# A change to a kernel

A Trainium2 kernel in raw Bass. Each change is traced through the code before it is run; then its result is given, and at the end why.

## The inputs

From the reference program:

~~~python
D_MODEL = 1024
BATCH = 1
SEQ = 256
DEPTH = 2
CTX_LEN = 256
GRID_W = 64
N_BRANCH = 3
BRANCH_W = D_MODEL // 2
RET_HEADS = 4
RET_DK = BRANCH_W // RET_HEADS
DIFF_HEADS = 4
DIFF_DV = BRANCH_W // DIFF_HEADS
DIFF_DQK = DIFF_DV // 2
MLP_GROUPS = 4
MLP_GW = BRANCH_W // MLP_GROUPS
CHUNK = 128
RET_CHUNK = 128
Q_BLOCK = 128
ROPE_BASE = 10000.0
EPS = 1e-6
KV_SIZES = (BRANCH_W, BRANCH_W, BRANCH_W, BRANCH_W)
REST_SIZES = (BRANCH_W,) * 7 + (N_BRANCH * D_MODEL,)
IN_SIZES = KV_SIZES + REST_SIZES
KV_COLS = 4 * BRANCH_W
IN_COLS = KV_COLS + 7 * BRANCH_W + N_BRANCH * D_MODEL
HEAD_DIM = 64
SB_HEADS = 8
FOX_HEADS = 8
DSA_HEADS = 8
DSA_KV_HEADS = 2
DSA_GROUP = DSA_HEADS // DSA_KV_HEADS
IDX_HEADS = 4
IDX_DIM = 64
BRANCH_WIDTH = SB_HEADS * HEAD_DIM
D_FF = 4 * D_MODEL
ROPE_THETA = 500000.0
ROT_DIM = HEAD_DIM // 4
TOPK_MAX = 256
NORM_EPS = 1e-6
COL_TOTAL = sum(COL_SIZES)
COL_SPLITS = tuple(sum(COL_SIZES[:i + 1]) for i in range(len(COL_SIZES) - 1))
def setup_inputs(seed=0):
    out = dict(first_inputs(seed))
    for name, value in second_inputs(seed + 1).items():
        if name != "x":
            out[name + "_2"] = value
    return out
def setup_inputs(seed=0):
    import zlib
    import numpy as np
    out = dict(_drawn_inputs(seed))
    spreads = {}
    factors = {'diff_lambda_k': 4.013, 'g_mix_2': 2.68, 'g_final_2': 2.712}
    for name, (base, spread) in spreads.items():
        noise = np.random.default_rng([zlib.crc32(name.encode()), seed]).standard_normal(out[name].shape)
        drawn = base * np.exp(spread * noise) if base else spread * noise
        out[name] = jnp.asarray(drawn.astype(out[name].dtype))
    for name, factor in factors.items():
        out[name] = (out[name] * factor).astype(out[name].dtype)
    return out
~~~

## The kernel

This version passes the check below. Parts that the changes do not touch are left out, as marked.

~~~python
import math
from contextlib import ExitStack, contextmanager
import numpy as np
import concourse.bass as bass
from concourse import mybir
F32, F32R, BF16, I32 = mybir.dt.float32, mybir.dt.float32r, mybir.dt.bfloat16, mybir.dt.int32
ACT, ALU, AX = mybir.ActivationFunctionType, mybir.AluOpType, mybir.AxisListType
P = 128
D = 1024
S = 256
TT = S // P
KT = D // P
CH = 512
SLAB_K = 2
MODZ, MODW, MODN = 8, 3, 256
SLOTS = 4
DEPTH = 2
W = 512
# ... lines 19 to 33 left out
RK, RV, DKc, DV, RQ, RG, DQ, DG, MU, MV, MG = (i * W for i in range(11))
# ... lines 35 to 37 left out
    def __call__(self, sem, n=1):
# ... lines 39 to 53 left out
def constants():
    p = np.arange(P)
    tok = np.arange(S, dtype=np.float32)
    rows, cols = (np.arange(S) // 64).astype(np.float32), (np.arange(S) % 64).astype(np.float32)
# ... lines 58 to 61 left out
        both = np.stack([np.cos(ang), np.sin(ang)], axis=1).astype(np.float32)
# ... lines 63 to 73 left out
    parts = dict(
        ident=np.eye(P, dtype=np.float32), pick=pick.reshape(P, -1), rope_r=angles(DK1), rope_d=angles(DH), reach=reach,
# ... lines 76 to 89 left out
def packs(inp, parts, half):
# ... lines 91 to 98 left out
    return dict(cond=cond, small=np.concatenate(small, axis=1), stage=np.concatenate(stage, axis=1),
                const=np.concatenate(list(parts.values()), axis=1), pos=by_part(inp["positions_2"][0]))
def build(nc, g, out):
    sizes = {k: v.shape[1] for k, v in constants()[0].items()}
    place = {"at": (nc.sbuf_base + 31) // 32 * 32}
    def sb_at(name, shape, dt, offset):
        return nc.alloc_sbuf_tensor_at(name, shape, dt, offset=offset)
    def sb(name, shape, dt=F32):
# ... lines 107 to 111 left out
    with ExitStack() as ctx:
        def sem(name):
            return ctx.enter_context(nc.semaphore(name))
        raw = sb("raw", [P, SLOTS, SLAB_K, CH])
        whi = sb("whi", [P, SLOTS, SLAB_K, CH], F32R)
        wlo = sb("wlo", [P, SLOTS, SLAB_K, CH], F32R)
# ... lines 118 to 124 left out
        dist_parts = [[sb_at("dist0", [P, 3, TT * S], F32, zb + 32768)],
                      [sb_at(f"dist1_{n}", [P, 2 - n, TT * S], F32, zb + at) for n, at in enumerate((16384, 38912))]]
        dists = [[part[:, a] for part in parts for a in range(part.shape[1])] for parts in dist_parts]
        wsins = [sb_at(f"wsin{n}", [P, 4, P], F32, zb + at) for n, at in enumerate((40960, 20480))]
        gate_row = sb_at("gate_row", [P, D], F32, zb + 32768)
        frelu = sb_at("frelu", [P, TT, CH], F32, zb)
        gfin = sb_at("gfin", [P, D], F32, zb + 24576)
        hparts = sb("hparts", [P, 2, KT, S], F32R)
        hhi, hlo = hparts[:, 0], hparts[:, 1]
        tb = place["at"]
        tT = sb("tT", [P, 4, H1, S])
        rtmp = sb("rtmp", [P, 4, W])
        stage = sb_at("stage", [P, 3 * P + 8 * DH], F32, place["rtmp"])
        dq = stage[:, 3 * P:3 * P + 4 * DH].rearrange("p (a n) -> p a n", a=4)
        dk = stage[:, 3 * P + 4 * DH:].rearrange("p (a n) -> p a n", a=4)
        decay = sb("decay", [P, H1, TT * S])
        hctx = [[sb_at(f"hctx{q}_{n}", [P, 2, S], F32R, zb + (n * 11 * W + at) * 4) for q, at in enumerate((RG, DG))] for n in range(2)]
# ... lines 142 to 147 stand in the diff
        uhi_last = sb_at("uhi_last", [P, 4, S], F32R, tb + 16384)
        ulo_last = sb_at("ulo_last", [P, 4, S], F32R, tb + 20480)
        uhi = sb_at("uhi", [P, 4, S], F32R, tb + 8192)
        ulo = sb_at("ulo", [P, 4, S], F32R, tb + 12288)
        o = sb("o", [P, 3, TT, W])
        junk = sb_at("junk", [P, D], F32, place["o"])
        normed = sb_at("normed", [P, TT, D], F32, place["o"] + D * 4)
# ... lines 155 to 175 left out
        modT = sb("modT", [P, 2, KT, 2])
        wsT = sb("wsT", [P, 4, P])
        const = sb("const", [P, sum(sizes.values())])
# ... lines 179 to 181 left out
        ident, later, every, upto = cst["ident"], cst["later"], cst["every"], cst["upto"]
# ... lines 183 to 230 left out
        assert place["at"] <= nc.sbuf_usable_end, (place["at"], nc.sbuf_usable_end)
        g_banks = ctx.enter_context(nc.psum_tensor("G", [P, 4, CH], F32))
        a_banks = ctx.enter_context(nc.psum_tensor("A", [P, 4, CH], F32))
        G = [g_banks[:, i] for i in range(4)]
        A = [a_banks[:, i] for i in range(4)]
        HB = [A[2], A[3], G[2], G[3]]
        HB_EDGE = [A[2], A[3], A[2], A[3]]
        HB_OUT = [A[0], A[1], A[2], A[3]]
        PAIR = [a_banks[:, 0:2], g_banks[:, 2:4]]
        OUT = [A[2], A[3]]
        STATE_BANKS = {0: [A[3], A[1]], 2: [A[2], A[3]]}
        UP = [[G[0], G[1]], [A[0], A[1]]]
# ... lines 243 to 248 left out
        cond_in, consts_in, params_in, ctx_in, x_in = (sem(n) for n in ("cond_in", "consts_in", "params_in", "ctx_in", "x_in"))
        ident_in, stage_in = sem("ident_in"), sem("stage_in")
        tables_in, gains_in, final_in = sem("tables_in"), sem("gains_in"), sem("final_in")
        modz_full = [sem(f"modz_full{i}") for i in range(MODZ)]
        modw_full = [sem(f"modw_full{i}") for i in range(MODW)]
        mod_used, mod_copied = sem("mod_used"), sem("mod_copied")
        gate_ready = sem("gate_ready")
        modw_used, rows_turned, rows_summed = sem("modw_used"), sem("rows_turned"), sem("rows_summed")
# ... lines 257 to 262 stand in the diff
        lg_exp, lg_ready, lam_dot, lam_exp = sem("lg_exp"), sem("lg_ready"), sem("lam_dot"), sem("lam_exp")
        ang_ready, sin_ready = sem("ang_ready"), sem("sin_ready")
        projected, evacuated, out_projected, out_evacuated = (sem(n) for n in (
            "projected", "evacuated", "out_projected", "out_evacuated"))
# ... lines 267 to 270 left out
        rms_ready, norm_ready, h_turned, h_high, h_split = (sem(n) for n in (
            "rms_ready", "norm_ready", "h_turned", "h_high", "h_split"))
# ... lines 273 to 302 left out
        N_FIRST = sizes["ident"] + sizes["pick"]
        LAYER_SLABS = 15 * SLOTS + 12 + 8 + 8 * 8
        slabs = 3 * (17 * SLOTS + 12 + 8) + 4 * SLOTS + DEPTH * LAYER_SLABS
# ... lines 306 to 323 left out
        def _(sp):
            w = Tally(sp)
            def slab(mat, row, col, slot, n=CH):
                sp.wait_ge(lo_ready, w(lo_ready))
                src = mat[bass.ds(row, SLAB_K * P), bass.ds(col, n)].rearrange("(k p) n -> p k n", p=P)
                sp.dma_start(raw[:, slot, :, 0:n], src).then_inc(raw_full[slot], 16)
# ... lines 330 to 336 left out
            def mod_slab():
# ... lines 338 to 341 left out
                src = flat["w_mod"][l * D + q * SLAB_K * P:l * D + (q + 1) * SLAB_K * P, c * CH:(c + 1) * CH]
                src = src.rearrange("(k p) n -> p k n", p=P)
                if i < 4 * SLOTS:
                    if i >= MODZ:
                        sp.wait_ge(mod_used, w(mod_used))
                    sp.dma_start(modz[:, i % MODZ], src).then_inc(modz_full[i % MODZ], 16)
                else:
# ... lines 349 to 354 stand in the diff
            def merge(wb, wo, row_b, row_o):
                for u in range(6):
                    for s in range(2):
                        slab(wb, row_b + (u % 3) * W + s * SLAB_K * P, (u // 3) * CH, 2 * (u % 2) + s)
                for s0 in (0, 2):
                    for n in range(D // CH):
                        for s in range(2):
                            slab(wo, row_o + (s0 + s) * SLAB_K * P, n * CH, 2 * n + s)
            for n, (is_x, l, full) in enumerate(PASSES):
                if full:
# ... lines 365 to 370 stand in the diff
                        chunk(flat["w_in"], l * D, MG + W + c * CH)
                else:
                    with w.loop(4, {lo_ready.name: SLOTS}) as i:
# ... lines 374 to 376 left out
            for l in range(DEPTH):
# ... lines 378 to 393 left out
            for t in range(TT):
                for c in range(D // CH):
                    cols = slice(c * CH, (c + 1) * CH)
                    if c == 0:
                        sp.wait_ge(out_scaled, w(out_scaled))
                    else:
                        sp.wait_ge(out_ready, w(out_ready))
                    sp.dma_start(out[0][t * P:(t + 1) * P, cols], x[:, t, cols]).then_inc(out_stored, 16)
            sp.wait_ge(out_stored, w(out_stored, 16 * TT * (D // CH)))
        @block.gpsimd
        def _(pool):
            w = Tally(pool)
            pool.memset(wlo[:].bitcast(F32), 0.0).then_inc(lo_ready, SLOTS)
            def low_chunk(n):
                for s in range(SLOTS):
# ... lines 409 to 418 stand in the diff
                low_chunks(LAYER_SLABS // SLOTS - 2 - (1 if l == DEPTH - 1 else 0))
        @block.scalar
        def _(act):
            w = Tally(act)
            def link(ins):
                ins.then_inc(act_step, 1)
                act.wait_ge(act_step, w(act_step))
            def split(slot, n=CH):
                act.wait_ge(raw_full[slot], w(raw_full[slot], 16))
                act.activation(whi[:, slot, :, 0:n], raw[:, slot, :, 0:n], ACT.Copy).then_inc(hi_ready, 1)
            def split_chunk_but_last(n=CH, beside=None):
                for s in range(SLOTS - 1):
                    act.wait_ge(weights_used, w(weights_used))
# ... lines 432 to 434 left out
            def evacuate(p, dst, func, scale=None, n=CH, beside=None):
                split_chunk_but_last(n, beside)
                for t in range(TT):
                    act.wait_ge(projected, w(projected))
                    act.activation(dst[t], G[2 * p + t][:, 0:dst[t].shape[-1]], func, scale=1.0 if scale is None else scale[t])\
                       .then_inc(evacuated, 1)
                split(SLOTS - 1, n)
                if beside is not None:
                    beside(SLOTS - 1)
# ... lines 444 to 447 left out
            def late_slab(n, dst, banks, scale=None, func=ACT.Copy):
                c, s = divmod(n, SLOTS)
                if s < SLOTS - 1:
                    act.wait_ge(weights_used, w(weights_used))
# ... lines 452 to 460 left out
            def columns(dst, c):
                return [dst[:, t, bass.ds(c, CH)] for t in range(TT)]
            def norm(src):
# ... lines 464 to 466 left out
                act.activation(rms[:, 0:TT], ss[:, 0:TT], ACT.Sqrt, bias=eps[:], scale=1.0 / D).then_inc(rms_ready, 1)
            def turned_high(scale, shift, banks=HB, quarters=range(4), high=h_pairs[0]):
                for q in quarters:
                    act.wait_ge(h_turned, w(h_turned))
                    for k in range(2 * q, 2 * q + 2):
                        part = banks[q][:, (k % 2) * S:(k % 2 + 1) * S]
                        if shift is None:
                            ins = act.activation(high[q][:, k % 2], part, ACT.Copy, scale=scale(k))
                        else:
                            ins = act.activation(high[q][:, k % 2], part, ACT.Identity, scale=scale(k), bias=shift(k))
                    ins.then_inc(h_high, 1)
            def stream_high(n, quarters):
                a = 0 if PASSES[n][0] else 1
                turned_high(lambda k: modT[:, 1, k, a:a + 1], lambda k: modT[:, 0, k, a:a + 1], HB if n == 0 else HB_EDGE,
                            quarters, (h_ctx_pairs if n == 2 else h_pairs)[0])
            def copy_turned(dsts, scales):
                for n, (dst, scale) in enumerate(zip(dsts, scales)):
                    act.wait_ge(turned, w(turned))
                    act.activation(dst, A[n % 4][:, 0:dst.shape[-1]], ACT.Copy, scale=scale).then_inc(turned_copied, 1)
            def split_high(dsts, bank=0):
                for n, dst in enumerate(dsts, bank):
                    act.wait_ge(split_turned, w(split_turned))
                    act.activation(dst, A[n % 4][:], ACT.Copy).then_inc(split_hi, 1)
            def two_kt(buf, n=KT):
                return [buf[:, 2 * q:2 * q + 2, :].rearrange("p k s -> p (k s)") for q in range(n // 2)]
            def square_sum(src, t, n):
# ... lines 493 to 495 left out
                if n == 0:
                    act.activation(dev[:, t:t + 1], part, ACT.Identity, scale=1.0 / D, bias=eps[:]).then_inc(dev_ready, 1)
                else:
                    act.wait_ge(dev_ready, w(dev_ready))
                    act.activation(rms[:, t:t + 1], part, ACT.Sqrt, scale=1.0 / D, bias=dev[:, t:t + 1]).then_inc(rms_ready, 1)
            def branch(u):
                act.wait_ge(weights_used, w(weights_used))
# ... lines 503 to 505 left out
            def close_by_column(ready, edge):
                for n in range(D // CH):
                    act.wait_ge(weights_used, w(weights_used))
# ... lines 509 to 513 left out
            def merge(more, in_first, final=False, beside=None, first=0, edge=None):
# ... lines 515 to 520 left out
                for s in range(SLOTS):
                    if s == 2:
                        split_high(two_kt(hhi)[2:4], 2)
                    act.wait_ge(weights_used, w(weights_used))
                    split(s)
                if final:
                    for c in range(D // CH):
                        act.wait_ge(gate_spread, w(gate_spread))
                        act.activation(gate_row[:, c * CH:(c + 1) * CH], A[c][:], ACT.Copy).then_inc(gate_copied, 1)
                    act.activation(rms[:, 15:16], eps[:], ACT.Sqrt)
                if final:
                    for t in range(TT):
                        for n in range(D // CH):
                            if t == TT - 1:
                                act.wait_ge(weights_used, w(weights_used))
# ... lines 536 to 545 left out
                for n in range(D // CH):
                    act.wait_ge(weights_used, w(weights_used))
                    split(2 * n)
                    for t in range(TT):
                        act.wait_ge(projected, w(projected))
                        act.activation(oproj[:, t, n * CH:(n + 1) * CH], G[2 * n + t][:], ACT.Copy).then_inc(out_evacuated, 1)
                    split(2 * n + 1)
            act.dma_start(cx[:], g["ctx"][0].rearrange("(t p) d -> p t d", p=P)).then_inc(ctx_in, 16)
            act.dma_start(const[:, 0:N_FIRST], g["p_const"][:, 0:N_FIRST]).then_inc(ident_in, 16)
            act.dma_start(small[:], g["p_small"]).then_inc(params_in, 16)
# ... lines 556 to 568 stand in the diff
            for n, (is_x, l, full) in enumerate(PASSES):
                if n == 0:
                    act.wait_ge(ctx_in, w(ctx_in, 16))
                    norm(cx)
                    act.wait_ge(lg_ready, w(lg_ready))
                    act.activation(lgt[:, 2], lgt[:, 1], ACT.Exp, scale=-1.0).then_inc(lg_exp, 1)
                    mod_copy(G[0], modrow, 4)
                    split(0)
                    act.wait_ge(modT_ready, w(modT_ready))
                    for s in range(1, SLOTS):
# ... lines 579 to 589 stand in the diff
                    for h in heads:
                        if h >= 2:
                            act.wait_ge(decay_built, w(decay_built))
                        if h == 1 and l == 0:
                            act.wait_ge(wsT_ready, w(wsT_ready))
                        act.activation(A[1 - h % 2][:] if l == 0 else e[:, h % 2, 0], dists[l][0], ACT.Exp, scale=lg[:, l, 0, h:h + 1])
                        act.activation(e[:, h % 2, 1], dists[l][1], ACT.Exp, scale=lg[:, l, 1, h:h + 1]).then_inc(decay_exp, 1)
                if is_x:
                    pass_by(0)
# ... lines 599 to 605 stand in the diff
                            ins = act.activation(reachv[:, a, d], lg[:, l, d], ACT.Exp,
                                                 scale=cst["reach"][:, 2 * a + d:2 * a + d + 1])
                    ins.then_inc(reach_ready, 1)
                heads_dst = [((cdkT[:] if a == 2 and not is_x else tT[:, a])[:, 2 * b:2 * b + 2], DH ** -0.5 if a == 3 else 1.0)
                             for a in range(4) for b in range(2)]
                def copy_heads(g):
                    act.wait_ge(turned, w(turned))
                    dst, scale = heads_dst[g]
                    act.activation(dst.rearrange("p h s -> p (h s)"), A[g % 2][:], ACT.Copy, scale=scale).then_inc(turned_copied, 1)
# ... lines 615 to 631 left out
                def copy_ws():
                    act.wait_ge(ws_turned, w(ws_turned))
                    act.activation(wsT[:].rearrange("p a i -> p (a i)"), A[0][:], ACT.Copy).then_inc(wsT_ready, 1)
# ... lines 635 to 638 left out
                if n == 0:
                    copy_ws()
                    act.wait_ge(lg_ready, w(lg_ready))
                    act.wait_ge(tables_in, w(tables_in, 16 * N_TABLE[l]))
# ... lines 643 to 647 left out
                def copy_states():
                    for b, bank in enumerate(STATE_BANKS[n]):
                        act.wait_ge(state_sum, w(state_sum))
                        act.activation(state[:, 2 * b:2 * b + 2].rearrange("p h d n -> p (h d n)"), bank[:], ACT.Copy,
                                       scale=DK1 ** -0.5).then_inc(state_copied, 1)
# ... lines 653 to 688 left out
                for h in range(H1):
                    for i in range(TT):
                        act.wait_ge(diff_max, w(diff_max))
                        for b in range(2):
                            ins = act.activation(e[:, i, b, 0:nk], A[2 * i + b][:, 0:nk], ACT.Exp,
                                                 bias=nmx[:, i, b:b + 1], accum_out=sums[:, i, b:b + 1])
# ... lines 695 to 701 left out
                    for i in range(TT):
                        act.wait_ge(diff_turned, w(diff_turned))
                        act.activation(aT[:, i, 0:nk], A[2 * i][:, 0:nk], ACT.Copy).then_inc(diff_aT, 1)
                    late_slab(late, late_dst, G[2:4])
                    late += 1
                    for t in range(TT):
                        act.wait_ge(diff_out, w(diff_out))
                        act.activation(o[:, 2, t, h * P:(h + 1) * P], G[t][:, 0:P], ACT.Copy).then_inc(diff_read, 1)
# ... lines 710 to 718 left out
                act.activation(rms[:], ss[:], ACT.Sqrt, bias=eps[:], scale=1.0 / P).then_inc(rms_ready, 1)
# ... lines 720 to 738 left out
                def beside_merge(u):
# ... lines 740 to 745 left out
                    if u == 3 and n == 1:
# ... lines 747 to 750 left out
                        act.wait_ge(tables_in, w(tables_in, 16 * N_TABLE[1]))
                    if u == 5 and n == 1:
                        decays((0, 1), 1)
                act.wait_ge(branches_ready, w(branches_ready, 3))
# ... lines 755 to 761 stand in the diff
                    stream_high(n + 1, (0, 1))
                merge(True, True, n == 3, beside_merge, edge=edge)
                if n < 3:
                    act.wait_ge(out_evacuated, w(out_evacuated, 2 * TT))
            act.wait_ge(x_updated, w(x_updated, 3))
            def gained_high(a, l, quarters):
                turned_high(lambda k: gT[:, a, bass.ds(l, 1), k], None, HB_OUT, quarters)
            def layer(l):
# ... lines 770 to 772 left out
                if l == 0:
                    for q in range(4):
                        act.wait_ge(h_turned, w(h_turned))
                        for k in range(2 * q, 2 * q + 2):
                            ins = act.activation(hhi[:, k, P:S], HB[q][:, k % 2 * P:(k % 2 + 1) * P], ACT.Copy,
                                                 scale=gT[:, 0, bass.ds(l, 1), k])
                        ins.then_inc(h_high, 1)
# ... lines 780 to 783 left out
                scale = [rstd[:, t:t + 1] for t in range(TT)]
# ... lines 785 to 787 left out
                def copy_beside(c, s):
                    for n in BESIDE.get((c, s), ()):
                        dst = t2[:, 2 * n:min(2 * n + 2, 25)].rearrange("p b s -> p (b s)")
                        act.wait_ge(turned, w(turned))
                        act.activation(dst, A[turns["n"] % 4][:, 0:dst.shape[-1]], ACT.Copy,
                                       scale=DH ** -0.5 if n // 2 in (0, 2, 4) else 1.0).then_inc(turned_copied, 1)
                        turns["n"] += 1
                for c, col in enumerate(SECOND):
                    evacuate((c + 1) % 2, [z2[:, t, col:col + CH] for t in range(TT)], ACT.Copy, scale,
                             beside=lambda s, c=c: copy_beside(c, s))
# ... lines 798 to 802 left out
                act.activation(fg[:, 1], fg[:, 1], ACT.Exp, scale=-1.0).then_inc(forget_exp, 1)
                act.wait_ge(forget_exp, w(forget_exp))
                act.activation(fg[:, 1], fg[:, 1], ACT.Ln, bias=one[:]).then_inc(forget_log, 1)
                for n in range(LATE_FIRST):
                    late_slab(n, late_dst, G[0:2], scale)
                def copy_weights(j):
                    act.wait_ge(sm_turned, w(sm_turned))
                    act.activation(tmp[:, j % 2, 1], PAIR[j % 2][:, :, 0:3 * P], ACT.Copy).then_inc(sm_copied, 1)
                def softmax(i):
                    bank = PAIR[i % 2]
                    act.wait_ge(sm_max, w(sm_max))
                    for b in range(2):
                        for t, cols in enumerate((slice(0, P), slice(P, 3 * P))):
                            ins = act.activation(bank[:, b, cols], bank[:, b, cols], ACT.Exp,
                                                 bias=nmx[:, 2 * (i % 2) + t, b:b + 1], accum_out=hsum[:, i % 2, t, b:b + 1])
# ... lines 818 to 882 left out
                def step(j):
                    for s in range(SLOTS - 1):
                        act.wait_ge(weights_used, w(weights_used))
# ... lines 886 to 891 left out
                    else:
                        for n, pair in enumerate(UP_PAIRS):
                            act.wait_ge(up_done, w(up_done))
                            act.activation(frelu[:, n].rearrange("p (b s) -> p b s", b=2), pair[:, :, S:2 * S], ACT.Copy)                               .then_inc(up_copied, 1)
                        split(SLOTS - 1)
                        relu_sum()
                    for s in range(SLOTS):
                        act.wait_ge(weights_used, w(weights_used))
# ... lines 900 to 915 left out
                for t in range(TT):
                    for n in range(D // CH):
                        if t == TT - 1:
                            act.wait_ge(weights_used, w(weights_used))
# ... lines 920 to 923 left out
                    act.activation(x[:, t, 0:CH], frelu[:, t], ACT.Copy, scale=rstd[:, t:t + 1]).then_inc(out_scaled, 1)
# ... lines 925 to 927 left out
        def _(dve):
            w = Tally(dve)
            def link(ins):
                ins.then_inc(dve_step, 1)
                dve.wait_ge(dve_step, w(dve_step))
            def norm(src):
                dve.wait_ge(rms_ready, w(rms_ready))
                link(dve.reciprocal(rstd[:, 0:TT], rms[:, 0:TT]))
                for t in range(TT):
                    dve.tensor_scalar(normed[:, t], src[:, t], rstd[:, t:t + 1], None, ALU.mult).then_inc(norm_ready, 1)
# ... lines 938 to 949 stand in the diff
                        link(ins)
                        both = banks[q].rearrange("p (k s) -> p k s", k=2)
                        ins = dve.tensor_tensor(low, both, high.bitcast(F32), ALU.subtract)
                    else:
                        for k, part in parts:
                            ins = dve.scalar_tensor_tensor(low[:, k % 2], part, scale(k), high[:, k % 2].bitcast(F32),
                                                           ALU.mult, ALU.subtract)
                    ins.then_inc(h_split, 1)
# ... lines 958 to 1003 left out
            def first_tile(l, b):
                dve.wait_ge(tile_turned, w(tile_turned))
                for q in range(2 * b, 2 * b + 2):
                    parts = [(k, gT[:, 0, bass.ds(l, 1), k], A[b][:, k % 4 * P:(k % 4 + 1) * P]) for k in range(2 * q, 2 * q + 2)]
# ... lines 1008 to 1097 left out
            def decay_rates():
# ... lines 1099 to 1111 left out
                dve.tensor_tensor(lg[:].rearrange("p l d h -> p (l d h)"), t1, acc, ALU.subtract).then_inc(lg_ready, 1)
            def other_constants():
                dve.wait_ge(consts_in, w(consts_in, 16 * N_CONST))
# ... lines 1115 to 1117 left out
                dve.tensor_reduce(lam[:], dq, AX.X, ALU.add).then_inc(lam_dot, 1)
# ... lines 1119 to 1124 left out
            def angles():
# ... lines 1126 to 1140 left out
                dve.tensor_scalar(ang[:, 3], ang[:, 3], -1.0, math.pi / 2, ALU.mult, ALU.add).then_inc(ang_ready, 1)
# ... lines 1142 to 1147 left out
            for n, (is_x, l, full) in enumerate(PASSES):
# ... lines 1149 to 1152 left out
                def decays(heads, l):
                    for h in heads:
                        dve.wait_ge(decay_exp, w(decay_exp))
                        both = A[1 - h % 2][:] if l == 0 else e[:, h % 2, 0]
                        link(dve.tensor_tensor(both, both, e[:, h % 2, 1], ALU.mult))
                        dve.tensor_tensor(decay[:, h], both, dists[l][2], ALU.mult).then_inc(decay_built, 1)
                stream_low(n, (range(4), (2, 3), (2, 3), (3,))[n])
                if n == 0:
                    mod_slabs(4)
                if n == 1:
                    residual(cx)
                if n == 3:
                    decays((1,), l)
# ... lines 1166 to 1195 left out
                if n == 0:
                    dve.wait_ge(tables_in, w(tables_in, 16 * N_TABLE[l]))
# ... lines 1198 to 1356 left out
            def layer(l):
# ... lines 1358 to 1450 left out
                for i in range(PAIRS + 2):
                    bank, own = PAIR[i % 2], tmp[:, i % 2]
                    if i < PAIRS:
                        dve.wait_ge(sb_log, w(sb_log))
                        parts = tmpr[:, i % 2]
# ... lines 1456 to 1547 left out
        def _(pe):
            w = Tally(pe)
            def product(bank, hi, lo, slot, kk, n, first, last):
                pe.matmul(bank, hi, whi[:, slot, kk, 0:n], start=first, stop=False)
                pe.matmul(bank, hi, wlo[:, slot, kk, 0:n], start=False, stop=False)
                return pe.matmul(bank, lo, whi[:, slot, kk, 0:n], start=False, stop=last)
            def slab(banks, hi, lo, s, n=CH, tiles=TT, ready=projected, fresh=False, slot=None, free=None):
                pe.wait_ge(lo_ready, w(lo_ready))
                if fresh:
                    pe.wait_ge(h_split, w(h_split))
                for t in range(tiles):
                    if free is not None:
                        pe.wait_ge(free, w(free))
                    for kk in range(SLAB_K):
                        k = s * SLAB_K + kk
                        cols = slice(t * P, (t + 1) * P)
                        ins = product(banks[t][:, 0:n], hi[s][:, kk, cols], lo[s][:, kk, cols], s if slot is None else slot, kk, n,
                                      k == 0, k == KT - 1)
                    if s == SLOTS - 1:
# ... lines 1567 to 1572 stand in the diff
                        pe.wait_ge(free, w(free, tiles))
                    slab(banks, hi, lo, s, n, tiles, ready, fresh)
            def late_slab(n, banks):
                c, s = divmod(n, SLOTS)
                slab(banks, *h_pairs, s, ready=late_projected, free=late_evacuated if s == 0 and c > 0 else None)
# ... lines 1578 to 1599 left out
            def turn_tokens(src, banks, quarters):
                for q in quarters:
                    for b in range(2):
                        k = 2 * q + b
                        for t in range(TT):
                            ins = pe.transpose(banks[q][:, b * S + t * P:b * S + (t + 1) * P], src[:, t, k * P:(k + 1) * P], ident)
                    ins.then_inc(h_turned, 1)
# ... lines 1607 to 1612 left out
            def turn_second_tile():
                for q in range(4):
# ... lines 1615 to 1618 left out
                    ins.then_inc(h_turned, 1)
# ... lines 1620 to 1713 left out
            def branch(u):
                b = u % 3
                for s in range(2):
                    slot = 2 * (u % 2) + s
                    pe.wait_ge(lo_ready, w(lo_ready))
# ... lines 1719 to 1728 left out
                    if s == 0:
                        ins.then_inc(weights_used, 1)
            def merge(ready, y, gate=None, late_bank=False, first=0, edge=None, turn=None):
# ... lines 1732 to 1762 left out
                for n in range(D // CH):
                    for s in range(2):
                        slab(G[2 * n:2 * n + 2], *h_pairs, 2 + s, ready=ready, slot=2 * n + s)
            pe.wait_ge(lo_ready, w(lo_ready, SLOTS))
            for n, (is_x, l, full) in enumerate(PASSES):
                if n == 0:
                    pe.wait_ge(silu_c, w(silu_c))
                    for c in range(4):
                        if c == 3:
                            pe.wait_ge(ident_in, w(ident_in, 16))
                            pe.wait_ge(norm_ready, w(norm_ready, TT))
                            turn_tokens(normed, HB, range(4))
                        for s in range(SLOTS):
                            mod_slab(G[0])
                    pe.wait_ge(mod_copied, w(mod_copied))
                    mod_turn(A[0], modrow)
                    for r in range(32):
                        pe.transpose(A[1][:, r % 4 * P:(r % 4 + 1) * P], normed[:, 0, r % 8 * P:(r % 8 + 1) * P], ident)
                elif n < 3:
                    pe.wait_ge(h_split, w(h_split, 2))
                    turn_tokens(normed, HB_EDGE, (2, 3))
                else:
                    pe.wait_ge(h_split, w(h_split))
                    turn_tokens(normed, HB_EDGE, (3,))
                if n < 3:
                    pe.sem_inc(evacuated, 2 * TT)
                h = h_ctx_pairs if n == 2 else h_pairs
                for c in range(2):
                    if n in (1, 2):
# ... lines 1792 to 1797 stand in the diff
                    for b in range(4):
                        ins = pe.transpose(A[0][:, b * P:(b + 1) * P], wsins[l][:, b], ident)
                    ins.then_inc(ws_turned, 1)
# ... lines 1801 to 1831 left out
                if n == 2:
# ... lines 1833 to 1836 left out
                    for s in range(SLOTS):
# ... lines 1838 to 1842 left out
                        elif s < SLOTS - 1:
# ... lines 1844 to 1848 left out
                            if s == 2:
                                pe.wait_ge(h_split, w(h_split))
# ... lines 1851 to 1854 left out
                elif is_x:
                    for c in range(4):
                        banks = G[2 * (c % 2):2 * (c % 2) + 2]
# ... lines 1858 to 1974 left out
            def layer(l):
# ... lines 1976 to 2029 left out
                def head_scores(i):
                    grp, p = divmod(i, PAIRS)
                    banks = [PAIR[i % 2][:, b] for b in range(2)]
# ... lines 2033 to 2066 left out
                def running_sum(j):
                    bank, parts = PAIR[j % 2], tmpr[:, j % 2]
# ... lines 2069 to 2123 left out
                def up(j, slabs, fresh=False):
                    for s in slabs:
# ... lines 2126 to 2128 left out
                        for f in range(CH // P):
                            part = UP[j][f // 2][:, (f % 2) * S:(f % 2 + 1) * S]
                            cols = slice(f * P, (f + 1) * P)
                            for kk in range(SLAB_K):
                                k = s * SLAB_K + kk
                                high, low = whi[:, s, kk, cols], wlo[:, s, kk, cols]
# ... lines 2135 to 2194 left out
def kernel(**inputs):
# ... lines 2196 to 2198 left out
    parts, dist, head, half = constants()
# ... lines 2200 to 2207 left out
~~~

## The check

Each version is built for the chip and then run in the instruction-level simulator with its race detector on. The run must end, and the outputs must be finite and agree with the reference within bounds. A version can fail by a data race, a semaphore race, a deadlock, NaN or inf, wrong values, a read of memory that it has not written, or a refusal by the build. The simulator fills memory that was never written with NaN and refuses most reads of bytes that still belong to an earlier tile. The race detector takes semaphore waits and drains, with what follows from them, as order. Queue order serves between TensorE's matmuls and transposes, except in the row-tile case below; on another engine it does not order a compute instruction's write after an earlier compute instruction's read, whatever the distance. It also counts as data races, when nothing orders them, two engines on one PSUM bank and 32-partition quadrant, reads included; two matmuls from different row tiles of one tiling mode into one bank and quadrant; and two Pool instructions in which different Q7 cores both read or both write the same 16 partitions, the cores being counted from each operand's start partition. A wait on an engine's compute instruction covers its earlier compute instructions. Most reads of SBUF or PSUM bytes last written under another tensor's name are refused, padding included.

## Change 1, to the kernel above

~~~diff
--- before.py
+++ after.py
@@ -142,6 +142,7 @@
         h_pairs = [[buf[:, 2 * q:2 * q + 2] for q in range(KT // 2)] for buf in (hhi, hlo)]
         h_ctx_pairs = [part + pairs[2:] for part, pairs in zip(([t[:] for t in hctx[0]], [t[:] for t in hctx[1]]), h_pairs)]
         oproj = sb_at("oproj", [P, TT, D], F32, tb + 8192)
+        scaled = sb_at("scaled", [P, 2, S], F32, tb)
         t2 = sb_at("t2", [P, 25, S], F32, tb)
         osplit = sb_at("osplit", [P, 3, 2, 4, S], F32R, tb)
         ohi, olo = osplit[:, :, 0], osplit[:, :, 1]
@@ -257,6 +258,7 @@
         gate_copied, squared = sem("gate_copied"), sem("squared")
         raw_full = [sem(f"raw_full{i}") for i in range(SLOTS)]
         hi_ready, lo_ready, weights_used = sem("hi_ready"), sem("lo_ready"), sem("weights_used")
+        first_half_low = sem("first_half_low")
         eps_set = sem("eps_set")
         act_step, dve_step = sem("act_step"), sem("dve_step")
         silu_c = sem("silu_c")
@@ -349,6 +351,12 @@
                     if i >= 4 * SLOTS + MODW:
                         sp.wait_ge(modw_used, w(modw_used))
                     sp.dma_start(modw[:, i % MODW], src).then_inc(modw_full[i % MODW], 16)
+            def first_tables():
+                sp.dma_start(const[:, N_FIRST:], g["p_const"][:, N_FIRST:]).then_inc(consts_in, 16)
+                part, = dist_parts[0]
+                n = part.shape[1] * TT * S
+                sp.dma_start(part[:].rearrange("p a n -> p (a n)"), g["k_dist"][:, 0:n]).then_inc(tables_in, 16)
+                sp.dma_start(wsins[0][:], g["mlp_w_s"][0].rearrange("a i j -> i a j")).then_inc(tables_in, 16)
             sp.dma_start(cT[:].rearrange("p k a -> p (k a)"), g["p_cond"]).then_inc(cond_in, 16)
             for _ in range(4 * SLOTS):
                 mod_slab()
@@ -365,6 +373,8 @@
                     for c, col in enumerate([RK, RQ, DKc, DQ, RV, DV] + LATE):
                         for s in range(SLOTS):
                             slab(flat["w_in"], l * D + s * SLAB_K * P, col, s)
+                            if n == 0 and (c, s) == (1, 0):
+                                first_tables()
                             for _ in range(MOD_BESIDE[n].count(c * SLOTS + s)):
                                 mod_slab()
                     for c in range(3 * D // CH):
@@ -409,10 +419,19 @@
                     pool.wait_ge(hi_ready, w(hi_ready))
                     pool.tensor_tensor(wlo[:, s, :, 0:n], raw[:, s, :, 0:n], whi[:, s, :, 0:n].bitcast(F32), ALU.subtract)\
                         .then_inc(lo_ready, 1)
+            def first_low_chunk():
+                pool.wait_ge(hi_ready, w(hi_ready))
+                for kk in range(SLAB_K):
+                    pool.tensor_tensor(wlo[:, 0, kk], raw[:, 0, kk], whi[:, 0, kk].bitcast(F32), ALU.subtract)\
+                        .then_inc((first_half_low, lo_ready)[kk], 1)
+                for s in range(1, SLOTS):
+                    pool.wait_ge(hi_ready, w(hi_ready))
+                    pool.tensor_tensor(wlo[:, s], raw[:, s], whi[:, s].bitcast(F32), ALU.subtract).then_inc(lo_ready, 1)
             def low_chunks(count):
                 with w.loop(count, {hi_ready.name: SLOTS}) as i:
                     low_chunk(CH)
-            low_chunks((slabs - DEPTH * LAYER_SLABS) // SLOTS + 1)
+            first_low_chunk()
+            low_chunks((slabs - DEPTH * LAYER_SLABS) // SLOTS)
             for l in range(DEPTH):
                 low_chunk(NARROW)
                 low_chunk(NARROW)
@@ -556,13 +575,13 @@
             act.wait_ge(eps_set, w(eps_set, 3))
             act.wait_ge(cond_in, w(cond_in, 16))
             act.activation(cond[:, 8:].rearrange("p (k n) -> p k n", k=KT)[:, :, 0:2], cT[:], ACT.Silu).then_inc(silu_c, 1)
-            def tables(l):
+            def second_tables():
                 at = 0
-                for part in dist_parts[l]:
+                for part in dist_parts[1]:
                     n = part.shape[1] * TT * S
                     act.dma_start(part[:].rearrange("p a n -> p (a n)"), g["k_dist"][:, at:at + n]).then_inc(tables_in, 16)
                     at += n
-                act.dma_start(wsins[l][:], g["mlp_w_s"][l].rearrange("a i j -> i a j")).then_inc(tables_in, 16)
+                act.dma_start(wsins[1][:], g["mlp_w_s"][1].rearrange("a i j -> i a j")).then_inc(tables_in, 16)
             def mod_copy(bank, dst, chunks=2):
                 act.wait_ge(mod_used, w(mod_used, chunks * SLOTS))
                 act.activation(dst[:], bank[:, 0:MODN], ACT.Copy).then_inc(mod_copied, 1)
@@ -579,11 +598,6 @@
                         stream_high(n, (s - 1,))
                         split(s)
                 stream_high(n, ((3,), (2, 3), (2, 3), (3,))[n])
-                if n == 0:
-                    def later_tables(s):
-                        if s == 1:
-                            act.dma_start(const[:, N_FIRST:], g["p_const"][:, N_FIRST:]).then_inc(consts_in, 16)
-                            tables(0)
                 if n in (1, 2):
                     norm(oproj)
                 def decays(heads, l):
@@ -599,7 +613,7 @@
                     if n == 3:
                         decays((2, 3), l)
                 else:
-                    evacuate(0, columns(z, RK), ACT.Copy, beside=later_tables if n == 0 else None)
+                    evacuate(0, columns(z, RK), ACT.Copy)
                 def reach(l):
                     for a in range(4):
                         for d in range(2):
@@ -755,7 +769,7 @@
                 if n == 3:
                     act.dma_start(esel[:].rearrange("p a n -> p (a n)").bitcast(F32), g["k_head"]).then_inc(gains_in, 16)
                 if n == 1:
-                    tables(1)
+                    second_tables()
                 def edge():
                     if n == 1:
                         act.wait_ge(modT_ready, w(modT_ready))
@@ -938,12 +952,19 @@
             def stream_low(n, quarters):
                 a = 0 if PASSES[n][0] else 1
                 turned_low(lambda k: modT[:, 1, k, a:a + 1], lambda k: modT[:, 0, k, a:a + 1], HB if n == 0 else HB_EDGE,
-                           quarters, h_ctx_pairs if n == 2 else h_pairs)
-            def turned_low(scale, shift, banks=HB, quarters=range(4), pairs=h_pairs):
+                           quarters, h_ctx_pairs if n == 2 else h_pairs, n == 0)
+            def turned_low(scale, shift, banks=HB, quarters=range(4), pairs=h_pairs, beside=False):
                 for q in quarters:
                     high, low = pairs[0][q], pairs[1][q]
+                    parts = [(k, banks[q][:, (k % 2) * S:(k % 2 + 1) * S]) for k in range(2 * q, 2 * q + 2)]
+                    if beside:
+                        for k, part in parts:
+                            ins = dve.tensor_scalar(scaled[:, k % 2], part, scale(k), shift(k), ALU.mult, ALU.add)
+                        link(ins)
+                        dve.wait_ge(h_high, w(h_high))
+                        dve.tensor_tensor(low, scaled[:], high.bitcast(F32), ALU.subtract).then_inc(h_split, 1)
+                        continue
                     dve.wait_ge(h_high, w(h_high))
-                    parts = [(k, banks[q][:, (k % 2) * S:(k % 2 + 1) * S]) for k in range(2 * q, 2 * q + 2)]
                     if shift is not None:
                         for k, part in parts:
                             ins = dve.tensor_scalar(part, part, scale(k), shift(k), ALU.mult, ALU.add)
@@ -1567,6 +1588,16 @@
                         ins.then_inc(ready, 1)
                 if s < SLOTS - 1:
                     ins.then_inc(weights_used, 1)
+            def first_slab(banks, hi, lo):
+                pe.wait_ge(first_half_low, w(first_half_low))
+                pe.wait_ge(h_split, w(h_split))
+                for kk in range(SLAB_K):
+                    if kk == 1:
+                        pe.wait_ge(lo_ready, w(lo_ready))
+                    for t in range(TT):
+                        cols = slice(t * P, (t + 1) * P)
+                        ins = product(banks[t][:], hi[0][:, kk, cols], lo[0][:, kk, cols], 0, kk, CH, kk == 0, False)
+                ins.then_inc(weights_used, 1)
             def chunk(banks, hi, lo, n=CH, free=None, tiles=TT, ready=projected, fresh=False):
                 for s in range(SLOTS):
                     if s == 0 and free is not None:
@@ -1792,6 +1823,9 @@
                         pe.wait_ge(out_evacuated, w(out_evacuated, TT))
                     pe.wait_ge(evacuated, w(evacuated, TT))
                     for s in range(SLOTS):
+                        if n == 0 and c == 0 and s == 0:
+                            first_slab(G[0:2], *h)
+                            continue
                         slab(G[2 * c:2 * c + 2], *h, s, fresh=c == 0 and (n == 0 or s >= 2), ready=rope_in if is_x else projected)
                 def turn_ws():
                     pe.wait_ge(tables_in, w(tables_in, 16 * N_TABLE[l]))
~~~

### Trace

1. The hunks in order:
 - New tensor `scaled`, [P, 2, S] F32, 2048 bytes per partition at `tb`, aliasing the start of `tT` and `t2`.
 - New semaphore `first_half_low`.
 - SP gets `first_tables()`: one `consts_in` DMA and two `tables_in` DMAs, called in pass 0 after slab (c, s) = (1, 0).
 - Pool gets `first_low_chunk()`, with slot 0 cut into kk = 0 and kk = 1; the loop count drops by one.
 - ACT: `tables(l)` becomes `second_tables()`; `later_tables` and its `beside` argument go away.
 - DVE `turned_low` gets `beside`, true for n == 0: scale-and-shift into `scaled`, then `h_high`, then the subtraction.
 - PE gets `first_slab` for slab 0 of chunk 0 in pass 0, on G[0] and G[1].

2. Space and aliasing of `scaled`. It is placed by `sb_at`, so no total grows. Its bytes are `tT[:, 0, 0:2]`. Does the later ACT write through `tT` follow the last DVE read? That read carries `h_split`; PE waits on `h_split` for all four slabs (one in `first_slab`, three by `fresh`) before the first `projected`. ACT waits `projected` in `evacuate(0, ...)`, ahead of the copies guarded by `turned`. ACT's wait on `projected` covers what PE had waited for by then, so this closes. What else occupies `tb` at start-up lies partly in lines left out.

3. Pool counts. The old loop ran (slabs − DEPTH·LAYER_SLABS)//SLOTS + 1. The bracket is 3·(68 + 12 + 8) + 16 = 280, so 71 chunks before; now 1 + 70. In `first_low_chunk`, kk = 0 raises `first_half_low` once and kk = 1 raises `lo_ready` once; slots 1 to 3 raise it once each. That is four `lo_ready` and four `hi_ready` waits, as a chunk needs. SP's refill of raw slot 0 waits for the fifth `lo_ready`, raised by kk = 1; the kk = 0 read is earlier on Pool and is covered. Both halves start at partition 0, so each Q7 core keeps its own partitions. This closes.

4. PE `first_slab`. It waits `first_half_low` ≥ 1 and `h_split` once. kk = 0 writes G[0] and then G[1] with `start` on the hi·whi product only; kk = 1 waits `lo_ready` and accumulates. Does interleaving t inside kk break a group? G[0] and G[1] are different banks, and the Trainium skill's PSUM page limits what `first_mm` clears to one bank, so the groups do not disturb each other. Slab 1 begins at k = 2, so `k == 0` is false and it goes on accumulating. `weights_used` rises once, as in `slab` for s < 3. Closes.

5. The moved tables. Before: ACT issued one `consts_in` DMA, then one dist part and one wsin for l = 0. Now SP issues the same three, 16 each, so the totals for `16 * N_CONST` and `16 * N_TABLE[0]` do not change. Could SP write `dist0` too early? Slab (1, 0) waits the fifth `lo_ready`, which needs ACT's `split(0)`, which comes after `mod_copy(G[0], modrow, 4)` and its wait for 16 `mod_used`. The first sixteen mod slabs are therefore consumed. `const[:, N_FIRST:]` is disjoint from the `ident_in` columns. No wait waits on its own issuer: SP needs only the first `lo_ready` beyond the memset. `PASSES` is left out, so the call is taken as reached. Closes on the printed lines.

6. DVE `turned_low` with `beside`, quarter 0. The bank is HB[0] = A[2]. The order on DVE is:
 `dve.tensor_scalar(scaled[:, k % 2], part, ...)` for k = 0 and 1, reading A[2]; `link(ins)`; only then `dve.wait_ge(h_high, ...)`; then the `tensor_tensor`.
 ACT meanwhile runs `stream_high(n, (s - 1,))` at s = 1: wait `h_turned`, then two `act.activation(high[q][:, k % 2], part, ACT.Identity, ...)`, also reading A[2], then `h_high`.
 Formerly `h_high` came first, so the DVE read followed ACT's read. Is there still an order now?

7. Candidates for that order. `modT_ready` releases ACT once modT exists; it places both reads after that point but not relative to each other. `h_turned` is raised by PE and speaks only of the transposes. `dve_step` is DVE's own. `h_split` goes to PE. The first ACT signal DVE takes inside the quarter is `h_high`, after its bank reads, and ACT waits for nothing from DVE between its reads and `modT_ready`. For quarter 1 (A[3]), DVE has seen quarter 0's `h_high` only, while ACT reads A[3] after it; quarter 2 (G[2]) and quarter 3 (G[3]) repeat this. So ACT and DVE read one bank, all four quadrants, with no order. The Trainium skill's PSUM page gives ScalarE read against VectorE read on one bank and quadrant as a `PSUM_COLLISION`, with wrong data for colliding readers. The check counts reads too.

8. Is the PE write at least ordered before the early DVE read? Its own `h_turned` wait is gone with the moved `h_high`. PE issues `turn_tokens` before `mod_turn`; the DVE lines leading to `modT` are left out, so a wait on `mod_turn` would cover it but cannot be confirmed here. The verdict does not need it.

9. Reuse of `scaled` over quarters. Quarter 0 ends with `dve.tensor_tensor(low, scaled[:], ...)`, which increments `h_split`. Quarter 1 starts directly with `tensor_scalar(scaled[:, 0], ...)`, then `scaled[:, 1]`. Does a wait stand between? `link` waited before the `tensor_tensor`, for the two `tensor_scalar`s; `h_high` was also waited before it. DVE never waits on `h_split`. The next `link` comes after the new writes. Thus the write of `scaled` in quarters 1, 2 and 3 follows an earlier read by queue order alone, which the check does not accept on this engine. The old code had a different bank per quarter and no such reuse. This is a second data race.

10. Read-after-write inside a quarter is fine: `link` on the second `tensor_scalar` covers both halves of `scaled`. Operands are legal: one PSUM input, F32 output to SBUF, `low` in F32R as before.

11. Weighing. Counts, banks of `first_slab` and the moved DMAs hold. The A[2] read by DVE beside ACT's read is met in quarter 0 of pass 0, and the unguarded rewrite of `scaled` in quarter 1; both are present whatever the schedule, and neither blocks progress. The forecast is a data race, first on the HB bank, then on `scaled`.

Verdict before the run: it fails with a data race (chance of passing: 3 in 100).

### Result

The version failed with a data race.

~~~text
PsumBankConflict: PSUM bank conflict (core 0): Activation READ(A) and the earlier DVE READ(A) both use PSUM bank 6, partitions 0-31, and nothing orders them: the earlier instruction is DVE instruction #29 and engine Activation is only synchronized with DVE instructions through #27.
Prior Instruction I-4394 : DVE TensorScalarPtr out=[dt.float32@scaled_76_set+256:[[512, 128], [1, 256]]] in=[dt.float32@A_set+1280:[[2048, 128], [1, 256]], dt.float32@modT_105_set+19:[[32, 128], [1, 1]], dt.float32@modT_105_set+3:[[32, 128], [1, 1]]] op0=AluOpType.mult reverse0=False op1=AluOpType.add reverse1=False apply_transpose=False is_tensor_scalar_addr=False is_scalar_tensor_tensor=False is_tensor_tensor_scan=False negate_second_output=False  update:S[dve_step]++1
Current Instruction I-1457 : ACT Activation wait:S[h_turned]>=1 out=[dt.float32r@hparts_66_set:[[4096, 128], [1, 256]]] in=[dt.float32@A_set+1024:[[2048, 128], [1, 256]], dt.float32@modT_105_set+1:[[32, 128], [1, 1]], dt.float32@modT_105_set+17:[[32, 128], [1, 1]], 0] func=ActivationFunctionType.Identity 
~~~

## Trying a fix

Step 6 found it: bank 6 is A[2]. ACT's I-1457 reads k = 0 while DVE #29, I-4394, has read k = 1 before `h_high`; ACT is synchronized only through #27. The wait must precede the read. Step 9's rewrite of `scaled` also needs a wait.

~~~diff
--- before.py
+++ after.py
@@ -959,8 +959,10 @@
                     parts = [(k, banks[q][:, (k % 2) * S:(k % 2 + 1) * S]) for k in range(2 * q, 2 * q + 2)]
                     if beside:
+                        if q > 0:
+                            dve.wait_ge(h_split, q)
+                        dve.wait_ge(h_high, w(h_high))
                         for k, part in parts:
                             ins = dve.tensor_scalar(scaled[:, k % 2], part, scale(k), shift(k), ALU.mult, ALU.add)
                         link(ins)
-                        dve.wait_ge(h_high, w(h_high))
                         dve.tensor_tensor(low, scaled[:], high.bitcast(F32), ALU.subtract).then_inc(h_split, 1)
                         continue
~~~

`h_high` now puts each DVE bank read after ACT's reads and PE's transposes. In pass 0, `h_split` has counted exactly q subtractions when quarter q starts, so its wait frees `scaled`; the literal count leaves the tally alone, and DVE's own earlier increments satisfy it. No space or increment changes. The left-out users of `tb` and the earlier issue of the tables could still hide a race, but the printed orders favour a pass. Chance of passing: 82 in 100.

The patched version passed the check.

The run confirms that the wait order and the `h_split` wait together pass; it does not test either alone, and the patched version was not run on a chip. The text before the run says that `h_split` has counted exactly q subtractions when quarter q starts. More exactly, q have been issued by then, and the wait holds DVE until the last of them has completed and been counted. The patch cures the bank conflict by restoring the old place of the `h_high` wait. The `h_split` wait is needed only because `scaled` is kept: the old code scaled in place in each quarter's own bank and reused no buffer. It gives up the early scaling beside ACT, so `h_high` again precedes DVE's bank reads; `scaled`, `first_slab`, the Pool halves and the table move stay.

## Why change 1 failed

The deciding rule is that two engines may not access one PSUM bank and 32-partition quadrant without order, reads included. The check states it, and the Trainium skill's PSUM page agrees: overlapping ScalarE and VectorE reads collide even at disjoint columns, and mostly return wrong data. A chip would be harmed where they overlap (not run). Before the change, the early `h_high` wait kept DVE's reads behind ACT's.

The trace in hindsight. Steps 6 and 7 decided it, and the message confirms them for quarter 0. One sentence of step 8 is false: it says that the DVE read's own `h_turned` wait is gone, but `turned_low` never waited on `h_turned`. That order came through ACT, which waits on `h_turned` before it raises `h_high`, and the patched version has it again, so step 8's doubt over left-out DVE lines falls away there. Step 9's second race is real by the check's rule, but no run reported it: the first message stopped at the bank, and the patched version already carries the `h_split` wait. Step 5 took `PASSES` and the reach of `first_tables` on trust. The counts, `first_slab` and the table move in steps 3 to 5 stand unchanged in the patched version, which passed.

To carry over. When a wait is moved below a PSUM read so that two engines can work side by side, check whether that wait also kept their reads of one bank and quadrant apart, since two reads collide as well. Check too that a staging buffer replacing per-quarter banks is not rewritten behind an unawaited read.
